# A change to a kernel

A Trainium2 kernel in Tile. Each change is traced through the code before it is run; then its result is given, and at the end why.

## The inputs

From the reference program:

~~~python
D_MODEL = 1024
BATCH = 1
SEQ = 1024
DEPTH = 1
N_MEM = 256
D_MIX = D_MODEL
ML_HEADS = 4
ML_DH = D_MIX // 2 // ML_HEADS
ML_W = ML_HEADS * ML_DH
ML_CHUNK = 64
CONV_W = 4
FX_HEADS = 8
FX_DH = (D_MIX - ML_W) // FX_HEADS
FX_W = FX_HEADS * FX_DH
Q_BLOCK = 128
X_HEADS = 4
X_DH = D_MODEL // X_HEADS
D_FF = 4 * D_MODEL
EPS = 1e-6
IN_SIZES = (2 * ML_W, ML_W, ML_W, ML_HEADS, ML_HEADS, FX_W, FX_W, FX_W, FX_HEADS)
IN_COLS = 4 * ML_W + 2 * ML_HEADS + 3 * FX_W + FX_HEADS
kernel_name = "hymba_mlstm_fox_hybrid"
_drawn_inputs = setup_inputs
def setup_inputs(seed: int = 0) -> dict:
    key = jax.random.key(seed)
    ks = jax.random.split(key, 24)
    f32 = jnp.float32
    def w(k, shape, fan_in):
        return jax.random.normal(k, shape, f32) * (fan_in ** -0.5)
    def gain(k, shape):
        return 1.0 + 0.1 * jax.random.normal(k, shape, f32)
    def small(k, shape):
        return 0.01 * jax.random.normal(k, shape, f32)
    return {
        "x": jax.random.normal(ks[0], (BATCH, SEQ, D_MODEL), f32),
        "mem": jax.random.normal(ks[1], (BATCH, N_MEM, D_MODEL), f32),
        "ln1": gain(ks[2], (DEPTH, D_MODEL)),
        "w_in": w(ks[3], (DEPTH, D_MODEL, IN_COLS), D_MODEL),
        "ml_conv_w": w(ks[4], (DEPTH, CONV_W, 2 * ML_W), CONV_W),
        "ml_conv_b": small(ks[5], (DEPTH, 2 * ML_W)),
        "ml_b_i": small(ks[6], (DEPTH, ML_HEADS)),
        "ml_b_f": 3.0 + 0.1 * jax.random.normal(ks[7], (DEPTH, ML_HEADS), f32),
        "ml_norm": gain(ks[8], (DEPTH, ML_W)),
        "fx_b_f": 3.0 + 0.1 * jax.random.normal(ks[9], (DEPTH, FX_HEADS), f32),
        "w_out": w(ks[10], (DEPTH, D_MIX, D_MODEL), D_MIX),
        "ln_x": gain(ks[11], (DEPTH, D_MODEL)),
        "ln_mem": gain(ks[12], (DEPTH, D_MODEL)),
        "w_xq": w(ks[13], (DEPTH, D_MODEL, D_MODEL), D_MODEL),
        "w_xkv": w(ks[14], (DEPTH, D_MODEL, 2 * D_MODEL), D_MODEL),
        "w_xo": w(ks[15], (DEPTH, D_MODEL, D_MODEL), D_MODEL),
        "ln2": gain(ks[16], (DEPTH, D_MODEL)),
        "w_ff1": w(ks[17], (DEPTH, D_MODEL, D_FF), D_MODEL),
        "w_ff2": w(ks[18], (DEPTH, D_FF, D_MODEL), D_FF),
        "ln_f": gain(ks[19], (D_MODEL,)),
    }
def setup_inputs(seed=0):
    import zlib
    import numpy as np
    out = dict(_drawn_inputs(seed))
    spreads = {}
    factors = {'ml_conv_b': 8.0,
     'ml_b_i': 64.0,
     'ml_b_f': 30.192,
     'fx_b_f': 31.696,
     'ln_x': 5.23,
     'ln_mem': 3.704}
    for name, (base, spread) in spreads.items():
        noise = np.random.default_rng([zlib.crc32(name.encode()), seed]).standard_normal(out[name].shape)
        drawn = base * np.exp(spread * noise) if base else spread * noise
        out[name] = __import__('jax').numpy.asarray(drawn.astype(out[name].dtype))
    for name, factor in factors.items():
        out[name] = (out[name] * factor).astype(out[name].dtype)
    return out
~~~

## The kernel

This version passes the check below. Parts that the changes do not touch are left out, as marked.

~~~python
from contextlib import ExitStack, contextmanager
import numpy as np
import concourse.bass as bass
import concourse.tile as tile
from concourse import mybir
from concourse._compat import with_exitstack
F32 = mybir.dt.float32
F32R = mybir.dt.float32r
AF = mybir.ActivationFunctionType
ALU = mybir.AluOpType
PSUM = bass.MemoryType.PSUM
DRAM = bass.MemoryType.DRAM
COMPUTE = (mybir.EngineType.PE, mybir.EngineType.Activation, mybir.EngineType.DVE, mybir.EngineType.Pool)
P = 128
T = 1024
TH = 512
D = 1024
KT = D // P
NM = 256
MLH = 4
FXH = 8
FXD = 64
XH = 4
DFF = 4096
KX = 1
CA, CB = {0: (2, 2), 1: (1, 2), 2: (1, 4)}[KX]
EPS = 1e-6
BIG = 1e30
def log1p_poly(degree=11):
    n = 400
    t = np.cos(np.pi * (np.arange(n) + 0.5) / n)
    x = (t + 1) / 2
    c = np.polynomial.chebyshev.Chebyshev.fit(x, np.log1p(x) / x, degree - 1, domain=[0, 1])
    return [float(v) for v in c.convert(kind=np.polynomial.Polynomial).coef[::-1]]
@with_exitstack
def hybrid_layer(ctx: ExitStack, tc: tile.TileContext, a: dict, out: bass.AP):
    nc = tc.nc
    v, s, g = nc.vector, nc.scalar, nc.gpsimd
    pool = ctx.enter_context(tc.tile_pool(name="sb", bufs=1))
    psum = ctx.enter_context(tc.tile_pool(name="ps", bufs=1, space=PSUM))
    dram = ctx.enter_context(tc.tile_pool(name="dr", bufs=1, space=DRAM))
    count = [0]
    def name(tag):
        count[0] += 1
        return f"{tag}_{count[0]}"
    def sb(tag, shape, bufs, dt=F32):
        return pool.tile(shape, dt, tag=tag, name=name(tag), bufs=bufs)
    def act(dt=F32R):
        return sb("act", [P, 8, TH], 7, dt)
    def quarters(dt=F32):
        t = act(dt).rearrange("p (i a) b -> p i (a b)", i=4)
        return [t[:, i] for i in range(4)]
    BUFS = dict(a=1, b=2, c=2, d=2, e=2, f=2, p=2, y=1)
    def w4(shape=(P, 1024), dt=F32):
        t = sb("w4", [P, 1024], 5, dt)[: shape[0]]
        return t.rearrange("p (a b) -> p a b", b=shape[2]) if len(shape) == 3 else t
    def z4():
        return sb("z4", [P, T + 3], 2)
    def w2(tag, n=512, dt=F32, p=P):
        return sb("r_" + tag, [P, 512], BUFS[tag], dt)[:p, :n]
    def col(tag, n=1, bufs=3):
        return sb("c_" + tag, [P, 8], bufs)[:, :n]
    PBUFS = dict(sc=3, mm=1, m2=1, tp=2, ov=1)
    def ps_tile(tag):
        return psum.tile([P, 512], F32, tag=tag, name=name(tag), bufs=PBUFS[tag])
    def sc():
        return ps_tile("sc")
    def tp():
        return ps_tile("tp")
    def ov_():
        return ps_tile("ov")
    turn = [0]
    banks = ["mm", "tp", "m2", "tp"]
    def mm():
        tag = banks[turn[0] % len(banks)]
        turn[0] += 1
        return ps_tile(tag)
    def const(n, shape, dt=F32):
        return pool.tile(shape, dt, tag=n, name=n, bufs=1)
# ... lines 80 to 93 left out
    vec = const("vec", [P, a["vec"].shape[1]])
    def split(hi, lo, src, scale=None):
        if scale is None:
            s.activation(hi, src, AF.Copy)
            return v.tensor_tensor(out=lo, in0=src, in1=hi.bitcast(F32), op=ALU.subtract)
        else:
            s.activation(hi, src, AF.Copy, scale=scale)
            return v.scalar_tensor_tensor(out=lo, in0=src, scalar=scale, in1=hi.bitcast(F32), op0=ALU.mult, op1=ALU.subtract)
# ... lines 102 to 104 left out
    def in_order():
# ... lines 106 to 109 left out
        for i in traced[start:]:
            if i.engine not in COMPUTE:
                continue
            if i.engine in last_of:
                tc.add_manual_dep(
# ... lines 115 to 119 left out
            last_of[i.engine] = i.name
    def rotate(*tags):
        spare[tags] = spare.get(tags, -1) + 1
        return w2(tags[spare[tags] % len(tags)])
    def weights(src, n=1024):
        return weight_parts(weight_load(src, n))
    def weight_load(src, n=1024):
        raw = sb("wr", [P, 1024], 2)[:, :n]
        load(raw, src)
        return raw
    def weight_parts(raw):
        n = raw.shape[1]
        hi = sb("wh", [P, 1024], 3, F32R)[:, :n]
        lo = sb("wl", [P, 1024], 3, F32R)[:, :n]
        split(hi, lo, raw)
        return hi, lo
    def mm3(ps, w, x, first, last, more=False):
        nc.tensor.matmul(ps, w[1], x[0], start=first, stop=False, skip_group_check=more)
        nc.tensor.matmul(ps, w[0], x[1], start=False, stop=False, skip_group_check=more)
        nc.tensor.matmul(ps, w[0], x[0], start=False, stop=last, skip_group_check=more)
    def both(pair, f):
        return f(pair[0]), f(pair[1])
# ... lines 142 to 155 left out
    def spread(ps, cols, n):
        for t in range(n):
            nc.tensor.matmul(ps[:, t * P : (t + 1) * P], cols[:, t : t + 1].broadcast_to([P, P]), ident, start=True, stop=True)
    def sum_cols(ps, src, n):
        for t in range(n):
            nc.tensor.matmul(ps[:, t : t + 1], src[:, t * P : (t + 1) * P], ones, start=True, stop=True)
    def square_sum(acc, x, first, by=s, add=v):
        sq = acc if first else w2("c")[:, : x.shape[-1]]
        if by is s:
            s.activation(sq, x, AF.Square)
        else:
            by.tensor_tensor(out=sq, in0=x, in1=x, op=ALU.mult)
        if not first:
            add.tensor_tensor(out=acc, in0=sq, in1=acc, op=ALU.add)
    def rsqrt_sums(acc, r, nt, parts=1, bank=None, over=None):
        ps = (bank or ov_)()
        for t in range(nt):
            for e in range(parts):
                at = (e * nt + t) * P
                nc.tensor.matmul(ps[:, t : t + 1], acc[:, at : at + P], ones, start=e == 0, stop=e == parts - 1)
        rsqrt_cols(r, ps[:, :nt], 1.0 / D, nt, over)
    def rsqrt_row(acc, r, nt, parts=1, bank=None, over=None):
        rsqrt_sums(acc, r, nt, parts, bank, over)
        rb = (bank or ov_)()
        spread(rb, r, nt)
        return rb[:, : nt * P]
    rowd = dram.tile([4, T], F32, name="rowd")
    def to_row(dst, cols, n, at, bank=None):
        ps = (bank or ov_)()
        nc.tensor.transpose(ps[:n, :P], cols, ident)
        s.activation(dst[:n, :P], ps[:n, :P], AF.Copy)
        load(at.rearrange("o (t q) -> (o t) q", t=n), dst[:n, :P])
        w = min(dst.shape[1], n * P)
        return load(dst, at[:, :w].broadcast_to([P, w]))
    row = const("row", [P, T])
    rcol = const("rcol", [P, 8])
    def proj(w, x, tiles, kn=KT, order=None, into=None):
        wv = both(w, lambda t: t.rearrange("p (k c) -> p k c", k=kn))
        for half, n in order or [(hf, n) for n in range(tiles) for hf in range(2)]:
            ps = mm() if into is None else into
            for k in range(kn):
                mm3(ps, both(wv, lambda t: t[:, k, n * P : (n + 1) * P]), both(x[half], lambda t: t[:, k]), k == 0, k == kn - 1)
            yield n, half, ps
    VEC = {}
    at = 0
# ... lines 201 to 204 left out
    kxd = dram.tile([XH, P, 2, 2, NM], F32, name="kxd")
    vxd = dram.tile([XH, P, 2, 2, NM], F32, name="vxd")
    hmd = dram.tile([P, 2, KT, NM], F32, name="hmd")
# ... lines 208 to 229 left out
    def mv_of(hd, t):
        return mv[hd // 2][:, t, hd % 2 * 256 : hd % 2 * 256 + 256]
    def mv_sink(t, c, ps):
        o = mv[c][:, t].rearrange("p (h e c) -> p h e c", h=2, e=2)
        split(o[:, :, 0], o[:, :, 1], ps.rearrange("p (h c) -> p h c", h=2), rcol[:, t : t + 1])
    def load_x(hf, i):
        for k in range(4 * i, 4 * i + 4):
            load(xs[hf][k], a["x"][:, k, hf * TH : hf * TH + TH])
    def load_x(hf, k):
        load(xs[hf][k], a["x"][:, k, hf * TH : hf * TH + TH])
    raws = [sb("wr", [P, 1024], 2) for _ in range(2)]
# ... lines 241 to 250 left out
    GC = 16
    WV = 256 + GC
    ws = [(sb("wh", [P, 1024], 3, F32R), sb("wl", [P, 1024], 3, F32R)) for _ in range(2)] + [(w4(dt=F32R), z4()[:, :1024].bitcast(F32R))]
    ws = [both(w, lambda z: z[:, : n * WV].rearrange("p (k c) -> p k c", k=n)) for w, n in zip(ws, (3, 3, 2))]
    tiles = [[ps_tile(t)[:, :WV] for t in ts] for ts in (("mm", "tp", "m2", "tp"), ("sc", "sc", "sc"))]
    def cut_x(hf, k):
        split(h[hf][0][:, k], h[hf][1][:, k], xs[hf][k], vec[:, VEC["ln1"] + k :][:, 0:1])
    def first_values(hf, k, ts):
        w = both(ws[k // 3], lambda z: z[:, k % 3])
        for t in ts:
            mm3(tiles[hf][t], both(h[hf], lambda z: z[:, k, t * P : (t + 1) * P]), w, k == 0, k == KT - 1)
    def cut_w(k):
        w = both(ws[k // 3], lambda z: z[:, k % 3, :256])
        split(*w, raws[k // 4][:, k % 4 * 256 : k % 4 * 256 + 256])
    def cut_gates(i):
        w = both(ws[i], lambda z: z[:, :, 256:])
        split(*w, wg_raw[:, 3 * i : min(3 * i + 3, KT)])
    wide = [w4() for _ in range(3)]
    pairs_ = lambda hf, k: (xa, xb)[hf][:, k - 1 : k + 1].rearrange("p a b -> p (a b)")
    def square_to(t, hf, k):
        s.activation(t, pairs_(hf, k), AF.Square)
    def add_to(t, u):
        return v.tensor_tensor(out=t, in0=t, in1=u, op=ALU.add)
    small = w4()
    GW = 12
    z, e, q, lf = (small[:, i:j].rearrange("p (t c) -> p t c", c=c) for i, j, c in ((0, 128, GC), (128, 224, GW), (224, 320, GW), (320, 416, GW)))
    def first_sink(hf, t):
        ps = tiles[hf][t]
        mv_sink(4 * hf + t, 0, ps[:, :256])
        v.tensor_scalar(out=z[:, 4 * hf + t], in0=ps[:, 256:], scalar1=rcol[:, 4 * hf + t : 4 * hf + t + 1], scalar2=None, op0=ALU.mult)
# ... lines 281 to 322 left out
    def row_first():
        to_row(row, rcol, 8, rowd[0:1])
# ... lines 325 to 338 left out
    on = w4((GW, T))
    g.memset(on, 1.0)
    rows = dram.tile([MLH, T], F32, name="rows")
    gcol = const("gcol", [P, 8, MLH])
    emc = const("emc", [P, 8, MLH])
    decay = dram.tile([2, 2, GW, T], F32, name="decay")
    def gate_rows():
        ips = []
        for hf in range(2):
# ... lines 348 to 351 left out
        for hf in range(2):
# ... lines 353 to 356 left out
        for hf in range(2):
# ... lines 358 to 365 left out
    def gate_cols():
        for dst, src in ((gcol, rel), (emc, steps)):
            tps = ov_()
            for j in range(8):
                nc.tensor.transpose(tps[:, j * MLH : (j + 1) * MLH], src[0:MLH, j * P : (j + 1) * P], ident[:MLH, :MLH])
            s.activation(dst.rearrange("p a b -> p (a b)"), tps[:, : 8 * MLH], AF.Copy if dst is gcol else AF.Exp, scale=1.0 if dst is gcol else -1.0)
        cut = (w4(dt=F32R)[:GW], w4(dt=F32R)[:GW])
        for sign in range(2):
            split(cut[0], cut[1], cum, 1.0 - 2.0 * sign)
            for p_ in range(2):
                load(decay[sign, p_], cut[p_].bitcast(F32))
    def token_major(w_src, sink, cs=(0, 1), between={}):
        for c in cs:
            ws = [both(weights(w_src[c, i]), lambda t: t.rearrange("p (k c) -> p k c", k=4)) for i in range(2)]
            for t in range(8):
                if t in between:
                    between[t]()
                hf, tt = divmod(t, 4)
                ps = mm()[:, 0:256]
                for k in range(KT):
                    x = both(h[hf], lambda z: z[:, k, tt * P : (tt + 1) * P])
                    mm3(ps, x, both(ws[k // 4], lambda z: z[:, k % 4]), k == 0, k == KT - 1)
                sink(t, c, ps)
    def conv_silu(n, hi, lo):
        w = weights(a["w_in"][n])
        z = z4()
        g.memset(z[:, 0:3], 0.0)
        for _, hf, ps in proj(w, h, 1):
# ... lines 394 to 432 left out
        hi, lo = c2[:, 0:P], c2[:, P:]
# ... lines 434 to 437 left out
    def carry(hd, q, y, m1, c, n_):
        e = w2("c")
        load(e, rows[hd : hd + 1, TH:].broadcast_to([P, TH]))
        s.activation(e, e, AF.Exp, bias=m1)
        ps = mm()
        mm3(ps, c, both(q, lambda t: t[:, TH:]), True, True)
        num, den = w2("f"), w2("b")
        v.tensor_tensor(out=num, in0=ps, in1=e, op=ALU.mult)
        v.scalar_tensor_tensor(out=den, in0=y[:, TH:], scalar=n_, in1=e, op0=ALU.mult, op1=ALU.mult)
        return num, den
    mix = dram.tile([2, 2, P, KT, TH], F32, name="mix")
    facd = dram.tile([MLH, T], F32, name="facd")
# ... lines 450 to 454 left out
        for hf in range(2):
# ... lines 456 to 500 left out
        for hf in range(2):
# ... lines 502 to 515 left out
    fqk = dram.tile([2, 2, 4, P, T], F32, name="fqk")
    def fx_project(which, n):
        w = weights(a["w_in"][12 + 4 * which + n])
        for _, hf, ps in proj(w, h, 1):
            lo = w2("p")
            v.scalar_tensor_tensor(out=lo, in0=ps, scalar=1.0 if which else FXD ** -0.5, in1=row[:, hf * TH : hf * TH + TH], op0=ALU.mult, op1=ALU.mult)
            hi = w2("p", dt=F32R)
            split(hi, lo.bitcast(F32R), lo)
            load(fqk[which, 0, n, :, hf * TH : hf * TH + TH], hi.bitcast(F32))
            load(fqk[which, 1, n, :, hf * TH : hf * TH + TH], lo)
    fvd = dram.tile([FXH, P, 8, 2 * FXD], F32, name="fvd")
    def fv_sink(t, c, ps):
        o = rotate("b", "p", "c").bitcast(F32R).rearrange("p (h e c) -> p h e c", h=4, e=2)
        split(o[:, :, 0], o[:, :, 1], ps.rearrange("p (h c) -> p h c", h=4), rcol[:, t : t + 1])
        load(fvd[4 * c : 4 * c + 4, :, t].rearrange("h p c -> p h c"), o.bitcast(F32).rearrange("p h e c -> p h (e c)"))
# ... lines 531 to 544 left out
        for _, hf, ps in proj(weights(a["w_in"][8 + hd]), h, 1):
# ... lines 546 to 570 left out
    def fx_load(hd):
        n, e = divmod(hd, 2)
        hs = stacks[hd % 2]
        rng = slice(e * FXD, e * FXD + FXD)
        lo_, up = slice(0, FXD), slice(FXD, P)
        for rows_, i, which, part in ((lo_, 0, 0, 0), (up, 0, 0, 1), (lo_, 1, 1, 0), (up, 1, 1, 0), (up, 2, 0, 0), (up, 3, 1, 1)):
            coming.append((hs[rows_, i], fqk[which, part, n, rng, :]))
        for at_, i, sign in ((0, 2, 0), (32, 3, 1)):
            coming.append((hs[at_ : at_ + 2, i], decay[sign, :, MLH + hd, :]))
    def fx_step():
        if coming:
            dst, src = coming.pop(0)
            load(dst.bitcast(F32), src)
    class Tile:
        def __init__(self, hd, i, pt):
            self.hd, self.i, self.pt = hd, i, pt
            self.wid = (i + 1) * P
            self.parts = [(c0, min(c0 + TH, self.wid)) for c0 in range(0, self.wid, TH)]
            self.mxs, self.dens = col("mx", 2), col("den", 2)
            self.ps = []
        def score(self, e):
            qs, kh, qs2, kl = (stacks[self.hd % 2][:, i] for i in range(4))
            it = slice(self.i * P, self.wid)
            c0, c1 = self.parts[e]
            c2 = max(c1, c0 + 256)
            sp = sc()
            nc.tensor.matmul(sp[:, : c2 - c0], qs2[:, it], kl[:, c0:c2], start=True, stop=False)
            nc.tensor.matmul(sp[:, : c2 - c0], qs[:, it], kh[:, c0:c2], start=False, stop=c1 < self.wid)
            if c1 == self.wid:
                nc.tensor.matmul(sp[:, c1 - c0 - P : c1 - c0], identb, causal, start=False, stop=True)
            self.ps.append(sp[:, : c1 - c0])
        def top(self, e):
            v.tensor_reduce(out=self.mxs[:, e : e + 1], in_=self.ps[e], axis=mybir.AxisListType.X, op=ALU.max, negate=True)
            if e:
                v.tensor_tensor(out=self.mxs[:, 1:2], in0=self.mxs[:, 0:1], in1=self.mxs[:, 1:2], op=ALU.min)
        def exp(self, e):
            s.activation(self.pt[:, slice(*self.parts[e])], self.ps[e], AF.Exp, bias=self.mxs[:, e : e + 1], accum_out=self.dens[:, e : e + 1])
            if e:
                s.activation(self.mxs[:, 0:1], self.mxs[:, 0:1], AF.Exp, bias=self.mxs[:, 1:2], scale=-1.0)
        def scale(self):
            den = self.dens[:, 0:1]
            if len(self.parts) > 1:
                v.scalar_tensor_tensor(out=den, in0=den, scalar=self.mxs[:, 0:1], in1=self.dens[:, 1:2], op0=ALU.mult, op1=ALU.add)
            v.reciprocal(den, den)
            for e, c in enumerate(self.parts):
                x = self.pt[:, slice(*c)]
                g.tensor_scalar(out=x, in0=x, scalar1=den, scalar2=self.mxs[:, 0:1] if e + 1 < len(self.parts) else 1.0, op0=ALU.mult, op1=ALU.mult)
    cut_turn = [0]
    class Values:
        def __init__(self, hd, hf, j, pts, fv, ov):
            self.hd, self.hf, self.j, self.pts, self.fv, self.ov = hd, hf, j, pts, fv, ov
            self.d0 = max(0, j - 4 * hf)
            self.last = j == 4 * hf + 3
        def turn(self):
            self.ps = tp()
            for d in range(self.d0, 4):
                nc.tensor.transpose(self.ps[:, d * P : (d + 1) * P], self.pts[d][:, self.j * P : (self.j + 1) * P], ident)
        def cut(self):
# ... lines 629 to 632 left out
            else:
                t = w4(dt=F32R)
                self.p = t[:, :TH], t[:, TH:]
            ph, pl = self.p
            if self.d0 == 3:
                for t in self.p:
                    g.memset(t[:, 256:384].bitcast(F32), 0.0)
            split(ph[:, c], pl[:, c], self.ps[:, c])
        def add(self):
            c0 = min(self.d0 * P, 256)
            for t in self.p[::-1]:
                nc.tensor.matmul(self.ov[:, c0:], self.fv[:, self.j], t[:, c0:], start=self.j == 0 and t is self.p[1], stop=self.last and t is self.p[0])
    om = {}
    def fx_close(hd, hf, ov):
        if hd % 2 == 0:
            om[hf] = w2("f")
        rng = slice(hd % 2 * FXD, hd % 2 * FXD + FXD)
        t = w2("c")
        s.activation(t[0:FXD], ov[FXD:], AF.Copy)
        v.tensor_tensor(out=om[hf][rng], in0=ov[0:FXD], in1=t[0:FXD], op=ALU.add)
    def fx_store(hd, hf):
        hi, lo = w2("y", dt=F32R), om[hf].bitcast(F32R)
        split(hi, lo, om[hf])
        load(mix[hf, 0, :, MLH + hd // 2], hi.bitcast(F32))
        load(mix[hf, 1, :, MLH + hd // 2], lo.bitcast(F32))
    rooms = {}
    def score_parts():
        for hd in range(FXH):
            for hf in range(2):
# ... lines 662 to 664 left out
                else:
                    t = [w4((P, 2, TH)) for _ in range(2)]
                    rooms[hd, hf] = [t[d // 2][:, d % 2, : (1 + d) * P] for d in range(4)]
                for d in range(4):
# ... lines 669 to 673 left out
    def fv_load(hd):
        t = w4((P, 8, P), F32R)
        load(t.bitcast(F32), fvd[hd])
        return t
    def value_steps():
        fvs = {0: fv_load(0)}
        for hd in range(FXH):
            for hf in range(2):
                ov = ov_()
                for j in range(4 * hf + 4):
                    yield Values(hd, hf, j, rooms[hd, hf], fvs[hd], ov)
                del rooms[hd, hf]
                if hf == 0 and hd + 1 < FXH:
                    fvs[hd + 1] = fv_load(hd + 1)
            del fvs[hd]
    x1d = dram.tile([2, P, KT, TH], F32, name="x1d")
    def mix_load(k0, k1, hf):
        t = act().rearrange("p (e k) c -> p e k c", e=2)
        for p_ in range(2):
            load(t[:, p_, : k1 - k0].bitcast(F32), mix[hf, p_, :, k0:k1])
        return [(t[:, 0, k], t[:, 1, k]) for k in range(k1 - k0)]
    def mix_tile(k, hf):
        t = z4()[:, :T].bitcast(F32R).rearrange("p (e c) -> p e c", e=2)
        for p_ in range(2):
            load(t[:, p_].bitcast(F32), mix[hf, p_, :, k])
        return t[:, 0], t[:, 1]
    def out_proj(w_src, src, hf, sink):
        kn = len(src)
        per = w_src.shape[2] // (kn * P)
        for n in range(KT):
            if n % per == 0:
                w = both(weights(w_src[n // per], kn * per * P), lambda t: t.rearrange("p (k c) -> p k c", k=kn))
            at_ = n % per * P
            ps = mm()
            for k in range(kn):
                mm3(ps, both(w, lambda t: t[:, k, at_ : at_ + P]), src[k], k == 0, k == kn - 1)
            sink(n, hf, ps)
    late = []
    def key_unit(n):
        def run(ws):
            w = both(ws[0], lambda t: t.rearrange("p (k c) -> p k c", k=KT))
            ps = mm()
            for k in range(KT):
                mm3(ps[:, :NM], both(w, lambda t: t[:, k]), (hm[:, 0, k], hm[:, 1, k]), k == 0, k == KT - 1)
                yield 1.5, k == KT - 1, lambda: sink(ps)
        def sink(ps):
            t = rotate("p", "a").rearrange("p (e c) -> p e c", e=2)
            v.tensor_tensor(out=t[:, 1], in0=ps[:, :NM], in1=row_m, op=ALU.mult)
            def store():
                split(t[:, 0].bitcast(F32R), t[:, 1].bitcast(F32R), t[:, 1])
                load(kxd[n // 2, :, :, n % 2], t)
            return store
        return [a["w_xk"][n]], run
    def value_unit(hd):
        def run(ws):
            ws = [both(w, lambda t: t.rearrange("p (k c) -> p k c", k=4)) for w in ws]
            for t in range(2):
                ps = mm()[:, :NM]
                for k in range(KT):
                    x = (hm[:, 0, k, t * P : (t + 1) * P], hm[:, 1, k, t * P : (t + 1) * P])
                    mm3(ps, x, both(ws[k // 4], lambda z: z[:, k % 4]), k == 0, k == KT - 1)
                    yield 1.5, k == KT - 1, lambda: sink(t, ps)
        def sink(t, ps):
            o = rotate("p", "a").bitcast(F32R).rearrange("p (e c) -> p e c", e=2)
            split(o[:, 0], o[:, 1], ps, rcol_m[:, t : t + 1])
            load(vxd[hd, :, :, t], o.bitcast(F32))
        return [a["w_xv"][hd, i] for i in range(2)], run
    mixes = {}
    def out_unit(hf, n):
        def run(ws):
            if n == 0 and hf == 0 or n == 4 and hf == 0:
                mixes[n // 4] = mix_load(0, MLH, n // 4) + [mix_tile(k, n // 4) for k in range(MLH, MLH + KX)]
            x = rotate("p", "a")
            load(x, a["x"][:, n, hf * TH : hf * TH + TH])
            w = both(ws[0], lambda t: t.rearrange("p (k c) -> p k c", k=MLH + KX))
            ps = mm()
            for k in range(MLH + KX):
                mm3(ps, both(w, lambda t: t[:, k]), mixes[hf][k], k == 0, k == MLH + KX - 1)
                yield 3.0, k == MLH + KX - 1, lambda: sink(x, ps)
        def sink(x, ps):
            v.tensor_tensor(out=x, in0=ps, in1=x, op=ALU.add)
            load(x1d[hf, :, n], x)
# ... lines 756 to 762 left out
    def raw_load():
        n = len(raws_)
        if n < len(sources):
            src = sources[n][1]
            raw = sb("wr", [P, 1024], 2)[:, : src.shape[-1]]
            last_raw[:] = [load(raw, src)]
            raws_.append(raw)
    def cut_half():
        n, e = divmod(halves[0], 2)
        raw = raws_[n]
        c = raw.shape[-1]
        if e == 0:
            cuts_.setdefault(sources[n][0], []).append(tuple(sb(t, [P, 1024], 3, F32R)[:, :c] for t in ("wh", "wl")))
        hi, lo = cuts_[sources[n][0]][-1]
        c = slice(e * c // 2, (e + 1) * c // 2)
        s.activation(hi[:, c], raw[:, c], AF.Copy)
        (v if e else g).tensor_tensor(out=lo[:, c], in0=raw[:, c], in1=hi[:, c].bitcast(F32), op=ALU.subtract)
        halves[0] += 1
        if e:
            raw_load()
    def cut_for(u, most=99):
        while most and halves[0] < 2 * len(sources) and sources[halves[0] // 2][0] <= u:
            cut_half()
            most -= 1
    now = [0]
    def filler():
        for u, (srcs, run) in enumerate(units):
            now[0] = u
            cut_for(u)
            yield from run(cuts_.pop(u))
    parts, steps_, fill = score_parts(), value_steps(), filler()
    scored, exped, adds, ended = [], [], [], []
    spent = [0.0]
    LAG, LEAD_ = 2, 13
    stores, topped = [], []
    def slot(values, until):
        with in_order():
            todo_ = late[:]
            late.clear()
            closing = bool(ended)
            while ended:
                fx_close(*ended[0])
                hd, hf, _ = ended.pop(0)
                if hd % 2:
                    stores.append((hd, hf, True))
            x = next(steps_, None) if values else None
            if x:
                x.turn()
            while adds and not closing and len(adds) >= (LAG if x else 1):
                y = adds.pop(0)
                y.add()
                if y.last:
                    ended.append((y.hd, y.hf, y.ov))
                    break
            tops = scored[:]
# ... lines 818 to 820 left out
            if x:
                x.cut()
                adds.append(x)
            exps = topped[:]
            topped[:] = tops
            for t, e in exps:
                t.exp(e)
            while exped:
                exped.pop(0).scale()
            exped.extend(t for t, e in exps if e == len(t.parts) - 1)
            fx_step()
            part = next(parts, None)
            if part:
                part[0].score(part[1])
                scored.append(part)
            late.extend(filter(None, [f() for f in todo_]))
            if stores and stores[0][2]:
                stores[0] = (*stores[0][:2], False)
            elif stores:
                fx_store(*stores.pop(0)[:2])
            while spent[0] < until:
                step = next(fill, None)
                if step is None:
                    break
                spent[0] += step[0]
                if step[1]:
                    late.append(step[2])
                    break
            n, e = divmod(halves[0], 2)
            if until and n < len(sources) and (e or sum(u >= now[0] for u, _ in sources[:n]) < 3):
                cut_half()
        return x
    fx_load(0)
    fx_load(1)
    while coming:
        fx_step()
    for i in range(LEAD_):
# ... lines 858 to 866 left out
    RATE, DELAY = 3.6, 3
    n = 0
    while slot(True, max(n - DELAY, 0) * RATE):
        n += 1
        if n == 2:
            cut_for(0)
    while adds or late or ended or stores:
        n += 1
        slot(False, (n - DELAY) * RATE)
    for step in fill:
        n, e = divmod(halves[0], 2)
        if n < len(sources) and (e or sum(u >= now[0] for u, _ in sources[:n]) < 3):
            cut_half()
        if step[1]:
# ... lines 881 to 885 left out
    for hf in range(2):
        hi, lo = act(), act()
        acc = w2("b")
        def full_sink(n, hf, ps):
            t = rotate("p", "d", "e")
            with tc.issue_after(last_raw[0].ins):
                load(t, x1d[hf, :, n])
            v.tensor_tensor(out=t, in0=ps, in1=t, op=ALU.add)
            done = load(x1d[hf, :, n], t)
            if hf == 0 and n == 1:
                with tc.issue_after(done.ins):
                    mix_fx.append(mix_load(MLH + KX, KT, 1))
            split(hi[:, n], lo[:, n], t, vec[:, VEC["ln_x"] + n :][:, 0:1])
            square_sum(acc, t, n == 0, add=g)
            if hf == 1 and n == KT - 3:
                mix_done.append(done)
            if hf and n == 2:
                row_second(0, acc0)
        def row_second(hf, acc):
            c = rcol[:, 4 * hf : 4 * hf + 4]
            rsqrt_sums(acc, c, 4)
            at = slice(hf * TH, hf * TH + TH)
            to_row(row[:, at], c, 4, rowd[2:3, at])
        out_proj(a["w_out_b"], mix_fx[hf], hf, full_sink)
        h2.append((hi, lo))
        acc0 = acc
    def cross_head(hd, hf, oh, ol):
        q = []
        for kk in range(2):
            t = [rotate(*tags).bitcast(F32R) for tags in ((("b",), ("c",)), (("p",), ("a", "y")))[kk]]
            for _, _, ps in proj(weights(a["w_xq"][2 * hd + kk]), h2, 1, order=[(hf, 0)], into=ps_tile(("mm", "m2")[kk])):
                split(*t, ps, 1.0 / 16.0)
            q.append(t)
        kx, vx = w4(dt=F32R), w4(dt=F32R)
        with tc.issue_after(mix_done[0].ins):
            load(kx.bitcast(F32), kxd[hd].rearrange("p e k c -> p (e k c)"))
# ... lines 922 to 941 left out
        for m in range(2):
            ps = tp()
            for i in range(4):
                nc.tensor.transpose(ps[:, i * P : (i + 1) * P], pr[:, i, m * P : (m + 1) * P], ident)
            split(*pts[m], ps)
        for kk in range(2):
            n = 2 * hd + kk
            ov = ov_()
            for m in range(2):
                mm3(ov, both(vx_parts, lambda z: z[:, m, kk * P : (kk + 1) * P]), pts[m], m == 0, m == 1)
            split(oh[:, n], ol[:, n], ov)
    x2d = dram.tile([P, KT // 2, 2, 2, TH], F32, name="x2d")
    ys, free = [[], []], []
    def y_next(hf):
        if not free:
            n = len(ys[0]) + len(ys[1])
            if n < 10:
                x = w4()
                free.extend((x[:, :TH], x[:, TH:]))
            else:
                free.append(w2("def"[(n - 10) % 3]))
        ys[hf].append(free.pop(0))
    NB = 8
    ORDER = ("11", "t1", "t3", "t2", "21", "t4", "22")
    right = [dram.tile([7, P, 2, 2, TH], F32, name=f"right{b}") for b in range(NB - 1)]
    plain = dram.tile([4, P, 2, 2, TH], F32, name="plain")
    cycle = ("sc", "mm", "tp", "sc", "m2", "tp", "sc", "ov")
    def bank():
        turn[0] += 1
        return ps_tile(cycle[turn[0] % 8])
    def sub(out_, x, y, by=v):
        by.tensor_tensor(out=out_, in0=x, in1=y, op=ALU.subtract)
    def h_tile():
        t = act()
        return t[:, 0:4], t[:, 4:8]
    H = {}
    def raw_pair(p_, n0, n1):
        raws = [sb("wr", [P, 1024], 2) if p_ % 2 else z4()[:, :1024] for _ in range(2)]
        for raw, n in zip(raws, (n0, n1)):
            load(raw, a["w_ff1"][n])
        return raws
    todo = [(b, k, 4 * b + k, 4 * b + 2 + k) for b in range(NB) for k in range(2)]
    cuts = {}
    def left_up(p_, group):
        if group == 0:
            raws[p_] = raw_pair(p_, *todo[p_][2:])
        r1, r2 = raws[p_]
        x11, x12, x21, x22 = r1[:, :TH], r1[:, TH:], r2[:, :TH], r2[:, TH:]
        hi, lo = (sb(t, [P, 1024], 3, F32R) for t in ("wh", "wl"))
        split(hi, lo, (r1, r2, r1)[group])
        if group == 0:
            h22, l22 = (w2(t, dt=F32R) for t in ("bc" if p_ else "ay"))
            split(h22, l22, x22)
            cuts[p_, 4] = both((h22, l22), lambda t: t.rearrange("p (k c) -> p k c", k=4))
            by = g if p_ > 1 else v
            sub(x11, x11, x21, by)
            by.tensor_tensor(out=x21, in0=x21, in1=x22, op=ALU.add)
            sub(x22, x22, x11, by)
            sub(x12, x12, x22, by)
        for e in range(2):
            cuts[p_, ((1, 2), (5, 6), (7, 3))[group][e]] = both((hi, lo), lambda t: t[:, e * TH : e * TH + TH].rearrange("p (k c) -> p k c", k=4))
        if group == 2:
            del raws[p_]
    raws = {}
    RIGHTS = {1: "11", 2: "21", 5: "t1", 6: "t2", 3: "22", 7: "t3", 4: "t4"}
    NP = len(todo)
    both_of = lambda p_: [(q_, i) for i in RIGHTS for q_ in (p_, p_ + 1)]
    jobs = both_of(0)
    for p_ in range(2, NP - 2):
        jobs += [(p_, 1)] + ([(p_ - 1, 4)] if p_ > 2 else []) + [(p_, i) for i in (5, 2, 6, 3, 7)]
    jobs += [(NP - 2, 1), (NP - 3, 4)] + both_of(NP - 2)[1:]
    GROUP = {1: 0, 2: 0, 5: 1, 6: 1, 7: 2, 3: 2}
    first = {}
    for at, (p_, i) in enumerate(jobs):
        if i in GROUP:
            first.setdefault((p_, GROUP[i]), at)
    prep = sorted(first, key=first.get)
    LEAD = 5
    def prepare(at):
        while prep and first[prep[0]] <= at + LEAD:
            left_up(*prep.pop(0))
    def cut_h(c, hf, ks=range(4)):
        k0 = 4 if c in ("21", "22", "t4") else 0
        for k in ks:
            ins = split(H[c][0][:, k], H[c][1][:, k], ys[hf][k0 + k])
        return ins
    accs = [w2("b") for _ in range(2)]
    inv = gcol.rearrange("p a b -> p (a b)")[:, :8]
    def xo_sink(n, hf, ps):
        t = rotate("p", "y", "a") if hf == 0 else w2("p")
        load(t, x1d[hf, :, n])
        v.tensor_tensor(out=t, in0=ps, in1=t, op=ALU.add)
        load(x2d[:, n // 2, n % 2, hf], t)
        square_sum(accs[hf], t, n == 0)
        y_next(hf)
        v.scalar_tensor_tensor(out=ys[hf][n], in0=t, scalar=vec[:, VEC["ln2"] + n : VEC["ln2"] + n + 1], in1=row[:, hf * TH : hf * TH + TH], op0=ALU.mult, op1=ALU.mult)
    def norm_factors(hf):
        ps = bank()
        sum_cols(ps[:, 0:4], accs[hf], 4)
        c = slice(4 * hf, 4 * hf + 4)
        v.tensor_scalar(out=inv[:, c], in0=ps[:, 0:4], scalar1=1.0 / D, scalar2=EPS, op0=ALU.mult, op1=ALU.add)
        for _ in range(2):
            v.tensor_tensor(out=inv[:, c], in0=inv[:, c], in1=rcol[:, c], op=ALU.mult)
    def first_half(n):
        for _, _, ps in proj(weights(a["w_xo"][n]), os_, 1, order=[(0, 0)]):
            xo_sink(n, 0, ps)
        c = "21" if n > 3 else "11"
        if n % 4 == 0:
            H[c] = h_tile()
        cut_h(c, 0, (n % 4,))
    os_ = []
    for hf in range(2):
        oh, ol = act(), act()
        for hd in range(XH):
            steps = cross_head(hd, hf, oh, ol)
            next(steps)
            if hf and hd == XH - 1:
                for n in range(2):
                    first_half(n)
            for _ in steps:
                pass
            if hd == hf == 0:
                row_second(1, acc0)
        os_.append((oh, ol))
    for n in range(2, KT):
        first_half(n)
    H.update({c: h_tile() for c in ("t1", "t2")})
    for n in range(KT):
        w = weights(a["w_xo"][n])
        if n == 1:
            norm_factors(0)
        if n in (1, 7):
            left_up(*prep.pop(0))
        for _, _, ps in proj(w, os_, 1, order=[(1, 0)]):
            xo_sink(n, 1, ps)
        k = n % 4
        sub(ys[0][k], ys[1][n], ys[0][k])
        cut_h("t2" if n > 3 else "t1", 0, (k,))
    H.update({c: h_tile() for c in ("22", "t3", "t4")})
    parts = [[ys[hf][4 * i + k] for k in range(4)] for i in range(2) for hf in range(2)]
    def third(k):
        y12, y22 = parts[1][k], parts[3][k]
        sub(y12, y22, y12)
        cut_h("t3", 1, (k,))
    def fourth(k):
        y11, y21 = parts[0][k], parts[2][k]
        sub(y21, y21, y11)
        cut_h("t4", 0, (k,))
    rest = [lambda k=k: cut_h("22", 1, (k,)) for k in range(4)] + [lambda k=k: third(k) for k in range(4)] + [lambda k=k: fourth(k) for k in range(4)]
    def squared(x, y):
        s.activation(x, y, AF.Relu)
        s.activation(x, x, AF.Square)
    class Pair:
        def __init__(self, p_):
            self.p_ = p_
            self.u = {}
        def add(self, out_, ps, x):
            v.tensor_tensor(out=out_, in0=ps, in1=x, op=ALU.add)
        def run(self, i, l):
            r = H[RIGHTS[i]]
            at_ = {1: "a", 2: "a", 5: "c", 3: "c", 6: "b", 7: "b", 4: "b"}[i]
            if i in (1, 5, 6):
                setattr(self, at_, bank())
            ps = getattr(self, at_)
            for k in range(4):
                mm3(ps, both(l, lambda t: t[:, k]), both(r, lambda t: t[:, k]), i in (1, 5, 6) and k == 0, k == 3, True)
            u = self.u
            if i == 1:
                self.p1 = w2("p") if 1 < self.p_ < NP - 2 else row[:, TH * (self.p_ % 2) :][:, :TH]
                s.activation(self.p1, ps, AF.Copy)
            elif i == 2:
                u["11"] = rotate("a", "y") if self.p_ > 1 else w2("p")
                squared(u["11"], ps)
            elif i == 5:
                t = w4()
                u["22"], self.t1 = t[:, :TH], t[:, TH:]
                self.add(u["22"], ps, self.p1)
# ... lines 1119 to 1132 left out
    def put(dst, x):
        hi = rotate("d", "e").bitcast(F32R)
        split(hi, x.bitcast(F32R), x)
        load(dst[0], hi.bitcast(F32))
        load(dst[1], x)
    def put_right(b, k, pair):
        u11, u12, u21, u22 = (pair.u[c] for c in ("11", "12", "21", "22"))
        t1 = pair.t1
        to = lambda c: [right[b][ORDER.index(c), :, p_, k] for p_ in range(2)]
        t = {}
        def one():
            sub(t1, u12, u11)
            put(to("11"), u11)
        def two():
            x = w4()
            t[2], t[4] = x[:, :TH], x[:, TH:]
            sub(t[2], u22, t1)
            sub(u12, u22, u12, g)
            put(to("t1"), t1)
        def four():
            sub(t[4], t[2], u21)
            put(to("22"), u22)
        return [one, two, lambda: put(to("t3"), u12), four, lambda: put(to("21"), u21), lambda: put(to("t2"), t[2]), lambda: put(to("t4"), t[4])]
    def put_plain(k, pair):
        f = lambda i, hf: lambda: put([plain[2 * i + k, :, p_, hf] for p_ in range(2)], pair.u[f"{i + 1}{hf + 1}"])
        return [f(i, hf) for hf in range(2) for i in range(2)]
    after = [None]
    def left(src):
        q = sb("wr", [P, 1024], 2)
        after[0] = load(q, src)
        q = q.rearrange("p (q c) -> p q c", q=4)
        q21, q11, q12, q22 = (q[:, i] for i in range(4))
        sums = z4()[:, :1024].rearrange("p (q c) -> p q c", q=4)
        s1, s2, s3, s4 = (sums[:, i] for i in range(4))
        for o, x, y, op in ((s1, q21, q22, ALU.add), (s2, s1, q11, ALU.subtract), (s3, q11, q21, ALU.subtract), (s4, s2, q12, ALU.subtract)):
            g.tensor_tensor(out=o, in0=x, in1=y, op=op)
        hq, lq = (w4(dt=F32R)[:, :768].rearrange("p (q c) -> p q c", q=3) for _ in range(2))
        split(hq, lq, q[:, 1:])
        hs, ls = (sb(t, [P, 1024], 3, F32R).rearrange("p (q c) -> p q c", q=4) for t in ("wh", "wl"))
        split(hs, ls, sums)
        f = lambda hi, lo, i: both((hi, lo), lambda t: t[:, i].rearrange("p (k c) -> p k c", k=2))
        return {1: f(hq, lq, 0), 2: f(hq, lq, 1), 3: f(hs, ls, 3), 4: f(hq, lq, 2), 5: f(hs, ls, 0), 6: f(hs, ls, 1), 7: f(hs, ls, 2)}
    stretches = [(n, hf) for n in range(KT) for hf in range(2)]
    held = []
    def stretch(n, hf):
        x = x2d[:, n // 2, n % 2, hf]
        if not held:
            held.append(rotate("d", "e"))
            load(held[0], x)
        else:
            t = held.pop()
            v.tensor_tensor(out=t, in0=t, in1=row[:, hf * TH : hf * TH + TH], op=ALU.mult)
            load(x, t)
    pairs = {}
    later = []
    for at, (p_, i) in enumerate(jobs):
        prepare(at)
        for _ in range(2 if at < 2 else 1):
            if rest and at:
                rest.pop(0)()
        if at == 6:
            norm_factors(1)
        if at == 30:
            to_row(row, inv, 8, rowd[3:4], bank)
        if at > 30 and at % 2 == 0 and stretches:
            stretch(*stretches[0])
            if at % 4 == 2:
                stretches.pop(0)
        if at == len(jobs) - 3:
            lefts = left(a["w_ff2q"][0, 0])
        if later:
            later.pop(0)()
        pair = pairs.setdefault(p_, Pair(p_))
        pair.run(i, cuts.pop((p_, i)))
        if i == 4:
            b, k = todo[p_][:2]
            later += put_right(b, k, pair) if b < NB - 1 else put_plain(k, pair)
            del pairs[p_]
    for f in later:
        f()
    SEVEN = (1, 5, 7, 6, 2, 4, 3)
    def rights(b, at):
        t = act()
        n = min(2, 7 - at)
        for e in range(n):
            load(t[:, 4 * e : 4 * e + 4].bitcast(F32), right[b][at + e].rearrange("p e k c -> p (e k) c"))
        return {SEVEN[at + e]: (t[:, 4 * e : 4 * e + 2], t[:, 4 * e + 2 : 4 * e + 4]) for e in range(n)}
    x2 = []
    def x2_load(m):
        if m % 2 == 0:
            x2.append(act(F32).rearrange("p (m i h) c -> p m i h c", m=2, i=2))
        load(x2[m // 2][:, m % 2], x2d[:, m])
    steps = [(b, m) for b in range(NB - 1) for m in range(4)]
    r = {}
    r.update(rights(0, 0))
    r.update(rights(0, 2))
    x2_load(0)
    r.update(rights(0, 4))
    r.update(rights(0, 6))
    def distances(op, m):
        x = x2[m // 2][:, m % 2]
        for i, hf in ((0, 1), (1, 0)):
            g.tensor_tensor(out=x[:, i, hf], in0=x[:, i, hf], in1=x[:, 1, 1], op=op)
    for at, (b, m) in enumerate(steps):
        now = lefts
        if m == 0:
            r_now, r = r, {}
        if at + 1 < len(steps):
            b1, m1 = steps[at + 1]
# ... lines 1242 to 1250 left out
        x = x2[m // 2][:, m % 2]
        x11, x12, x21, x22 = (x[:, i, j] for i in range(2) for j in range(2))
        held = {}
        for i, of, y, op in ((1, 1, x22, ALU.add), (5, 5, x22, ALU.add), (7, 7, x22, ALU.add), (6, 6, x22, ALU.add), (2, 1, x11, ALU.add), (4, 5, x21, ALU.subtract), (3, 7, x12, ALU.subtract)):
            if of == i:
                held[of] = bank()
            ps = held[of]
            for k in range(2):
                mm3(ps, both(now[i], lambda t: t[:, k]), both(r_now[i], lambda t: t[:, k]), of == i and k == 0, k == 1, True)
            v.tensor_tensor(out=y, in0=y, in1=ps, op=op)
        if b == NB - 2:
            distances(ALU.add, m)
    us = []
    for i in range(2):
        t = act()
        for e in range(2):
            load(t[:, 4 * e : 4 * e + 4].bitcast(F32), plain[2 * i + e].rearrange("p e h c -> p (e h) c"))
            us.append(both((0, 2), lambda z: t[:, 4 * e + z : 4 * e + z + 2].rearrange("p h c -> p (h c)")))
    w = {}
    def last_weights(i):
        raw = weight_load(a["w_ff2"][i])
        if i < 3:
            w[i] = weight_parts(raw)
        else:
            w[i] = w4(dt=F32R), w4(dt=F32R)
            split(*w[i], raw)
        w[i] = both(w[i], lambda t: t.rearrange("p (k c) -> p k c", k=4))
    def finish(acc, hf, c0, wid, parts, last):
        rb = rsqrt_row(acc, col("r", wid // P), wid // P, parts, bank, inv[:, 4 * hf + c0 // P :][:, : wid // P])
        if not last:
            at_ = row[:, hf * TH + c0 : hf * TH + c0 + wid]
            s.activation(at_, rb, AF.Copy)
            rb = at_
        yield
        for k in range(0, KT, 2):
            y = x2[k // 4][:, k // 2 % 2, :, hf, c0 : c0 + wid]
            v.tensor_tensor(out=y, in0=y, in1=rb.rearrange("p (o c) -> p o c", o=1).broadcast_to([P, 2, wid]), op=ALU.mult)
            load(out[:, k : k + 2, hf * TH + c0 : hf * TH + c0 + wid], y)
            yield
    ending = iter(())
    for hf, c0, c1 in ((0, 0, TH), (1, 0, 256), (1, 256, TH)):
# ... lines 1292 to 1294 left out
        for n in range(KT):
# ... lines 1296 to 1301 left out
            v.tensor_tensor(out=y, in0=ps, in1=y, op=ALU.add)
            if n == KT - 1 and parts == 2:
                s.activation(acc[:, wid:], y, AF.Square)
            else:
                square_sum(acc[:, :wid], y, n == 0)
            s.activation(y, y, AF.Copy, scale=vec[:, VEC["ln_f"] + n :][:, 0:1])
            if n:
                next(ending, None)
        ending = finish(acc, hf, c0, wid, parts, c1 == TH and hf)
    for _ in ending:
        pass
# ... lines 1313 to 1348 left out
def kernel(**inputs):
    import concourse.bacc as _bacc
    from concourse.bass_utils import run_bass_kernel_spmd as _run
    arrays = _layout(inputs)
    nc = _bacc.Bacc("TRN2", target_bir_lowering=False, num_devices=1)
    aps = {n: nc.dram_tensor(n, x.shape, mybir.dt.from_np(x.dtype), kind="ExternalInput").ap() for n, x in arrays.items()}
    out = nc.dram_tensor("out", [P, KT, T], F32, kind="ExternalOutput").ap()
    with tile.TileContext(nc, schedule_with_timeline_sim=True) as tc:
        hybrid_layer(tc, aps, out)
    r = _run(nc, [arrays], core_ids=[0])
    y = r.results[0]["out"]
    return np.ascontiguousarray(y.transpose(2, 1, 0)).reshape(1, T, D)
~~~

## The check

Each version is built for the chip and then run in the instruction-level simulator with its race detector on. The run must end, and the outputs must be finite and agree with the reference within bounds. A version can fail by a data race, a semaphore race, a deadlock, NaN or inf, wrong values, a read of memory that it has not written, or a refusal by the build. The simulator fills memory that was never written with NaN and refuses most reads of bytes that still belong to an earlier tile. Tile gives a tile its slot at its first write; tiles of one tag take their slots in the order in which the code first writes them, while other ready work may be reordered; a deadlock over slots is found when the kernel is built.

## Change 1, to the kernel above

~~~diff
--- before.py
+++ after.py
@@ -982,22 +982,24 @@
         return raws
     todo = [(b, k, 4 * b + k, 4 * b + 2 + k) for b in range(NB) for k in range(2)]
     cuts = {}
+    def sums_up(p_):
+        r1, r2 = raw_pair(p_, *todo[p_][2:])
+        t = sb("wl", [P, 1024], 3, F32R).bitcast(F32)
+        raws[p_] = r1, r2, t
+        x11, x12, x21, x22 = r1[:, :TH], r1[:, TH:], r2[:, :TH], r2[:, TH:]
+        h22, l22 = (w2(t, dt=F32R) for t in ("bc" if p_ else "ay"))
+        split(h22, l22, x22)
+        cuts[p_, 4] = both((h22, l22), lambda t: t.rearrange("p (k c) -> p k c", k=4))
+        s3, s4 = t[:, :TH], t[:, TH:]
+        by = g if p_ > 1 else v
+        sub(s3, x11, x21, by)
+        by.tensor_tensor(out=x21, in0=x21, in1=x22, op=ALU.add)
+        sub(x22, x22, s3, by)
+        sub(s4, x12, x22, by)
     def left_up(p_, group):
-        if group == 0:
-            raws[p_] = raw_pair(p_, *todo[p_][2:])
-        r1, r2 = raws[p_]
-        x11, x12, x21, x22 = r1[:, :TH], r1[:, TH:], r2[:, :TH], r2[:, TH:]
-        hi, lo = (sb(t, [P, 1024], 3, F32R) for t in ("wh", "wl"))
-        split(hi, lo, (r1, r2, r1)[group])
-        if group == 0:
-            h22, l22 = (w2(t, dt=F32R) for t in ("bc" if p_ else "ay"))
-            split(h22, l22, x22)
-            cuts[p_, 4] = both((h22, l22), lambda t: t.rearrange("p (k c) -> p k c", k=4))
-            by = g if p_ > 1 else v
-            sub(x11, x11, x21, by)
-            by.tensor_tensor(out=x21, in0=x21, in1=x22, op=ALU.add)
-            sub(x22, x22, x11, by)
-            sub(x12, x12, x22, by)
+        x = raws[p_][(0, 1, 2)[group]]
+        hi, lo = sb("wh", [P, 1024], 3, F32R), x.bitcast(F32R)
+        split(hi, lo, x)
         for e in range(2):
             cuts[p_, ((1, 2), (5, 6), (7, 3))[group][e]] = both((hi, lo), lambda t: t[:, e * TH : e * TH + TH].rearrange("p (k c) -> p k c", k=4))
         if group == 2:
@@ -1016,10 +1018,13 @@
         if i in GROUP:
             first.setdefault((p_, GROUP[i]), at)
     prep = sorted(first, key=first.get)
+    firsts = sorted((at, p_) for (p_, group), at in first.items() if group == 0)
     LEAD = 5
     def prepare(at):
         while prep and first[prep[0]] <= at + LEAD:
             left_up(*prep.pop(0))
+        while firsts and firsts[0][0] <= at + 9:
+            sums_up(firsts.pop(0)[1])
     def cut_h(c, hf, ks=range(4)):
         k0 = 4 if c in ("21", "22", "t4") else 0
         for k in ks:
@@ -1070,6 +1075,8 @@
         w = weights(a["w_xo"][n])
         if n == 1:
             norm_factors(0)
+        if n in (1, 5):
+            sums_up(firsts.pop(0)[1])
         if n in (1, 7):
             left_up(*prep.pop(0))
         for _, _, ps in proj(w, os_, 1, order=[(1, 0)]):
@@ -1172,16 +1179,16 @@
         split(hs, ls, sums)
         f = lambda hi, lo, i: both((hi, lo), lambda t: t[:, i].rearrange("p (k c) -> p k c", k=2))
         return {1: f(hq, lq, 0), 2: f(hq, lq, 1), 3: f(hs, ls, 3), 4: f(hq, lq, 2), 5: f(hs, ls, 0), 6: f(hs, ls, 1), 7: f(hs, ls, 2)}
-    stretches = [(n, hf) for n in range(KT) for hf in range(2)]
+    stretches = list(range(KT))
     held = []
-    def stretch(n, hf):
-        x = x2d[:, n // 2, n % 2, hf]
+    def stretch(n):
+        x = x2d[:, n // 2, n % 2].rearrange("p h c -> p (h c)")
         if not held:
-            held.append(rotate("d", "e"))
+            held.append(w4())
             load(held[0], x)
         else:
             t = held.pop()
-            v.tensor_tensor(out=t, in0=t, in1=row[:, hf * TH : hf * TH + TH], op=ALU.mult)
+            v.tensor_tensor(out=t, in0=t, in1=row, op=ALU.mult)
             load(x, t)
     pairs = {}
     later = []
@@ -1194,9 +1201,9 @@
             norm_factors(1)
         if at == 30:
             to_row(row, inv, 8, rowd[3:4], bank)
-        if at > 30 and at % 2 == 0 and stretches:
-            stretch(*stretches[0])
-            if at % 4 == 2:
+        if at > 30 and at % 4 == 0 and stretches:
+            stretch(stretches[0])
+            if at % 8 == 4:
                 stretches.pop(0)
         if at == len(jobs) - 3:
             lefts = left(a["w_ff2q"][0, 0])
~~~

### Trace

1. The diff, in order.
 - `sums_up(p_)` is new. It takes two raws from `raw_pair` (tag "wr", 2 slots, if `p_` is odd; tag "z4", 2 slots, if even), a third tile `t` from "wl" (3 slots), and `h22`/`l22` from "r_b"/"r_c" or "r_a"/"r_y". It writes the sums, with `s3`, `s4` in `t`.
 - `left_up` now takes only a "wh" tile. `lo` is the raw (or `t`) itself, bitcast, written in place.
 - `firsts` and a second loop in `prepare` are new, with a lead of 9 jobs.
 - The second `w_xo` loop calls `sums_up` at n = 1 and n = 5. `left_up` stays at n = 1 and 7.
 - `stretch` moves whole [P, 1024] rows through a "w4" tile, one index n instead of (n, hf).
 - The job loop calls it every fourth job and pops at `at % 8 == 4`.

2. Arithmetic of `sums_up`. Old: x11 becomes x11-x21, x21 becomes x21+x22, x22 becomes x22-(x11-x21), x12 becomes x12-x22(new). New: `s3` = x11-x21, x21 and x22 as before, `s4` = x12-x22(new). Group 0 splits `r1`, still x11|x12, into operands 1 and 2. Group 1 splits `r2` into 5 and 6. Group 2 splits `t` = s3|s4 into 7 and 3, the values that `r1` held before. `h22` is split from x22 before x22 is overwritten. The values agree.

3. In-place split. `s.activation(hi, src, AF.Copy)` reads x, then `v.tensor_tensor(out=lo, in0=src, in1=hi.bitcast(F32), op=ALU.subtract)` writes over x at the same addresses, element for element. Both accesses are on the same tile, so Tile orders the write after the ScalarE read. Both SBUF inputs are full 128-partition tiles starting at partition 0. Legal.

4. The in-place form lengthens lifetimes. Before, a raw was last read by the group 2 split. Now `r1` is an operand of the matmuls of jobs 1 and 2, `r2` of jobs 5 and 6, and `t` of jobs 7 and 3. The slots of "wr", "z4" and "wl" are therefore held until those matmuls.

5. Job indices. `both_of(0)` gives (0,1)@0, (1,1)@1, (0,2)@2, (1,2)@3, (0,5)@4, (1,5)@5, (0,6)@6, (1,6)@7, (0,3)@8, (1,3)@9, (0,7)@10, (1,7)@11, (0,4)@12, (1,4)@13. Pair 2 starts at 14, pair 3 at 20, pair 4 at 27, and so on every 7 up to pair 13 at 90; pair 14 starts at 97, pair 15 at 99, 112 jobs in all. `prep` begins (0,0), (1,0), (0,1), (1,1). `firsts` begins (0,0), (1,1), (14,2), (20,3). So n = 1 runs `sums_up(0)` and `left_up(0,0)`, n = 5 runs `sums_up(1)`, and n = 7 runs `left_up(1,0)`. Each `raws[p_]` exists before its `left_up`.

6. First trips of the xo loop. At n = 1, `sums_up(0)` takes both "z4" slots and one "wl". Do later trips of this loop need "z4"? `weights` uses "wr", "wh", "wl" only, and `cut_h`, `sub`, `xo_sink` take none. "wl" keeps two slots for trips 2 to 4, enough for one `lo` per trip. "wh" holds the tile of `left_up(0,0)` and has two left. These trips proceed.

7. Trip n = 5. The line `w = weights(a["w_xo"][n])` comes first, so raw5 is in "wr". Then `sums_up(firsts.pop(0)[1])` runs with p_ = 1, and `raw_pair` executes `sb("wr", [P, 1024], 2) if p_ % 2 else ...` twice, so `r1` and `r2` occupy both "wr" slots (once raw5 and its predecessor are cut). The order of first writes in "wr" is ..., raw5, r1, r2, raw6, raw7.

8. Trip n = 6. `weights(a["w_xo"][6])` runs `raw = sb("wr", [P, 1024], 2)` and loads it. Both slots belong to `r1` and `r2`. Which accesses free one?
 - `r1`: the readers and writers in `sums_up(1)`, then `split(hi, lo, x)` of `left_up(1,0)`, then the matmuls of jobs (1,1) and (1,2).
 - `r2`: the split of `left_up(1,1)`, then the matmuls of jobs (1,5) and (1,6).

9. Could `r1` be released early by reordering? Its right-hand sides `H["11"]` and `H["21"]` are made in `first_half`, so that data is ready. But `left_up(1,0)` is called at n = 7, after `w = weights(a["w_xo"][7])`, and needs a tile of tag "wh". In code order the "wh" tiles are w6's hi, w7's hi, then that of `left_up(1,0)`. Tiles of one tag are first written in code order, so the split of `left_up(1,0)` cannot write its hi before w6's hi is written. w6's hi is written by `s.activation(hi, src, AF.Copy)` from raw6, which has no slot. The cycle is: raw6 waits for `r1`'s release, `r1` waits for `left_up(1,0)`'s hi, and that waits for w6's hi, which waits for raw6.

10. Could `r2` open the ring instead? `left_up(1,1)` is called later still, in `prepare(0)`, so its "wh" tile is also behind w6's. Besides, job (1,6) multiplies by `RIGHTS[6]` = "t2", made by `cut_h("t2" ...)` for n = 4 to 7 from `ys[1][6]` and `ys[1][7]`, which need the products of w6 and w7. This path is closed twice.

11. Why did the old placement not have this? There `raw_pair(1, ...)` ran inside `left_up(1,0)` at n = 7, after raw7 was already taken, so no `w_xo` raw followed `r1` and `r2`. That loop was the last user of "wr" before the jobs. The earlier call at n = 5 places raw6 and raw7 behind them.

12. Later jobs, briefly. `sums_up(2)` falls at job 5 and takes "z4" again, freed by jobs 2 and 6, with no "z4" needed in between. `sums_up(3)` falls at job 11, after job 7 has freed pair 1's "wr". Its `t` follows t0, freed at job 10. No similar ring appears there.

13. `stretch`. It loads at 32, 40, ..., 88 and stores at 36, 44, ..., 92, so n = 0 to 7 all complete before job 112. `x2d[:, n // 2, n % 2]` is [P, 2, TH], flattened to [P, 1024], matching `row` as hf halves. The "w4" tile adds one user among five; values are unchanged.

14. Weighing. The arithmetic and the stretches hold. The slot ring at "wr"/"wh" for w_xo trip 6 follows from printed lines alone and does not depend on timing, since tag order forces it. The forecast is that the build finds a deadlock over slots in the second `w_xo` loop.

Verdict before the run: it deadlocks (chance of passing: 3 in 100).

### Result

The version deadlocked.

~~~text
DeadlockException: Deadlock detected!
Tile z4_1727_9311 (needed by I-9313, InstDMACopy from kernel.py::981) is waiting for a slot of tag 'z4' of pool 'sb' (bufs=2); all of that tag's slots are held by z4_1657_8886, z4_1658_8887.
Tile wr_1699_9123 (needed by I-9124, InstDMACopy from kernel.py::128) is waiting for a slot of tag 'wr' of pool 'sb' (bufs=2); all of that tag's slots are held by wr_1690_9073, wr_1691_9074.
Tile act_1715_9213 (needed by I-9294, InstActivation from kernel.py::97) is waiting for a slot of tag 'act' of pool 'sb' (bufs=7); all of that tag's slots are held by act_1478_7883, act_1479_7884, act_1594_8503, act_1625_8702, act_1645_8829, act_1646_8830, act_1714_9212.
If the tiles on a line above must be live at the same time, raise bufs= for their tag or give some of them another tag.
  line 1363, in kernel: with tile.TileContext(nc, schedule_with_timeline_sim=True) as tc:
~~~

## Trying a fix

Steps 8 and 9 found this. `wr_1699_9123`, loaded by I-9124, is trip 6's raw; its holders `wr_1690_9073` and `wr_1691_9074` are pair 1's `r1` and `r2`. The "z4" and "act" waits follow. `sums_up(1)` must come after the last `w_xo` raw, at n = 7.

~~~diff
--- before.py
+++ after.py
@@ -1076,5 +1076,5 @@
         if n == 1:
             norm_factors(0)
-        if n in (1, 5):
+        if n in (1, 7):
             sums_up(firsts.pop(0)[1])
         if n in (1, 7):
~~~

At n = 7 `weights` has already taken the last `w_xo` raw, so nothing in "wr" queues behind pair 1 before jobs can free it. `sums_up(1)` still precedes `left_up(1, 0)`. "wl" then holds `t` of pair 0, the last `lo` and `t` of pair 1, which fits 3. What remains is a second fault hidden so far: the earlier sums in the jobs, or the "w4" tile of `stretch` beside left-out users. The counts of "z4", "wr", "r_b" and "r_c" work out, so a pass is likely. Chance of passing: 87 in 100.

The patched version was refused by the build.

~~~text
DOES NOT COMPILE: [INTERNAL_ERROR] [NCC_INLA001] Unhandled exception with message: === BIR verification failed ===
Reason: Instruction output is consumed by FP32r matmult I-9222 but is not rounded to FP32r
Instruction: I-8888
Opcode: DMACopy
Instruction Source: (DMACopy: I-8888)Source Kernel "kernel:"File "kernel.py",line 981
Output index: 0
Argument AP:
Access Pattern: [[1027,128],[1,1024]]
Offset: 0
Memory Location: {z4_1657_8886}@SB<0,146016>(128x4108)#Internal DebugInfo: <z4_1657_8886||[128, 1027]>
[cut]
~~~

### A second try, on top of the first

The first fault is gone: the build gets past slot allocation, and one that it hid shows. The verifier names DMACopy I-8888 into `z4_1657_8886`, pair 0's `r1`, loaded in full fp32; FP32r matmul I-9222 consumes that location. The likely reading, the message being cut, is that overwriting it with `lo = x.bitcast(F32R)` does not clear the unrounded writer. Step 3 called that in-place split legal. `r2` has the same slip, and so has `t`, whose `s3` and `s4` are fp32 sums. Each `lo` needs its own tile. With "wl" back for that, `t` would crowd its three slots, so `s3` and `s4` go back over `r1`, which is possible only after group 0's cut. The early loads and the `h22` cut stay in `sums_up`.

~~~diff
--- before.py
+++ after.py
@@ -984,21 +984,20 @@
     cuts = {}
     def sums_up(p_):
-        r1, r2 = raw_pair(p_, *todo[p_][2:])
-        t = sb("wl", [P, 1024], 3, F32R).bitcast(F32)
-        raws[p_] = r1, r2, t
-        x11, x12, x21, x22 = r1[:, :TH], r1[:, TH:], r2[:, :TH], r2[:, TH:]
+        raws[p_] = raw_pair(p_, *todo[p_][2:])
+        x22 = raws[p_][1][:, TH:]
         h22, l22 = (w2(t, dt=F32R) for t in ("bc" if p_ else "ay"))
         split(h22, l22, x22)
         cuts[p_, 4] = both((h22, l22), lambda t: t.rearrange("p (k c) -> p k c", k=4))
-        s3, s4 = t[:, :TH], t[:, TH:]
-        by = g if p_ > 1 else v
-        sub(s3, x11, x21, by)
-        by.tensor_tensor(out=x21, in0=x21, in1=x22, op=ALU.add)
-        sub(x22, x22, s3, by)
-        sub(s4, x12, x22, by)
     def left_up(p_, group):
-        x = raws[p_][(0, 1, 2)[group]]
-        hi, lo = sb("wh", [P, 1024], 3, F32R), x.bitcast(F32R)
-        split(hi, lo, x)
+        r1, r2 = raws[p_]
+        x11, x12, x21, x22 = r1[:, :TH], r1[:, TH:], r2[:, :TH], r2[:, TH:]
+        hi, lo = (sb(t, [P, 1024], 3, F32R) for t in ("wh", "wl"))
+        split(hi, lo, (r1, r2, r1)[group])
+        if group == 0:
+            by = g if p_ > 1 else v
+            sub(x11, x11, x21, by)
+            by.tensor_tensor(out=x21, in0=x21, in1=x22, op=ALU.add)
+            sub(x22, x22, x11, by)
+            sub(x12, x12, x22, by)
         for e in range(2):
             cuts[p_, ((1, 2), (5, 6), (7, 3))[group][e]] = both((hi, lo), lambda t: t[:, e * TH : e * TH + TH].rearrange("p (k c) -> p k c", k=4))
~~~

Every matmul operand now sits in a tile written only by `split`, as in the passing kernel, so the verifier has no unrounded writer to name. The sums are again the old ones, in the old order. Raws are free after the group 2 cut, before the pair two later needs them. The new risk is the lead of 9: `h22` of pair p waits for job 4 of pair p - 2, which needs nothing later, so no ring should form. The wider `stretch` is yet to be simulated. Chance of passing: 90 in 100.

The patched version passed the check.

The patch cures both faults: pair 1's raws follow the loop's last raw, and each `lo` has its own tile. It gives up the early sums, the in-place `lo` and pair 1's earlier call. Early loads, the `h22` cut and the wider `stretch` remain; no run tested them alone, and none was on a chip. "Every matmul operand" is too wide: `mix_tile` loads operands by DMA. `h22` of pair 2 waits for `accs[1]`, not for pair 0.

## Why change 1 failed

For the slots the deciding rule is the check's own: tiles of one tag are first written in code order. `left_up(1, 0)` therefore cannot overtake trip 6 in "wh", and `left_up(1, 1)` comes later still. Before the change `raw_pair` ran inside `left_up` at n = 7, so no `w_xo` raw was left to queue behind pair 1.

The second rule is the build's, as its refusal states it: the build can refuse an instruction whose output an FP32r matmul consumes if that output is not rounded. The refused one is the load of pair 0's raw, whose bytes the in-place `lo` later overwrites. That the later rounded write does not clear the load is the likely reading. What protected these lines before was the separate "wl" tile: its writer was the rounding subtraction of `split`, while loads and fp32 sums stayed in tiles that no matmul read. `mix_tile` also loads operands by DMA and is accepted.

The trace in hindsight. The forecast was right, and steps 7 to 9 decided it. Two sentences prove false. In step 4, before the change only `r1` was last read by the group 2 split, while `r2` was last read by the group 1 split; the ring does not depend on it. In step 3, "Legal." holds for the order of the accesses and the start partitions, but the build refused the in-place form once the ring was gone.

Recounted: pair 2 starts at job 14, pair 3 at 20, pair 13 at 90, 112 jobs in all; stretches load at 32 to 88 and store at 36 to 92. Step 13 is borne out, since the patched version keeps that edit and passes. Step 12's claim that no similar ring follows is supported by the first try, which kept `t` and the in-place `lo` and got past slot allocation. Step 2's new sums were never simulated: the build refused the version that had them, and the patched version computes the old ones. The ring itself rests on printed lines.

To carry over. When a change takes the slots of a shared tag earlier in a loop, list the later trips' first writes of that tag, and check that whatever releases those slots does not itself wait, through the code order of another tag or through data, on one of those trips. When it also turns a staging tile into an FP32r matmul operand, look at all writers of that tile, the load included: the build may ask each of them for a rounded output.
